# A change to a kernel

A Trainium2 kernel in Tile. Each change is traced through the code before it is run; then its result is given, and at the end why.

## The inputs

From the reference program:

~~~python
D_MODEL = 2048
BATCH = 1
SEQ = 512
DEPTH = 1
GRID_W = 64
CTX_LEN = 256
RWKV_WIDTH = 1024
RWKV_HEAD = 64
RWKV_HEADS = RWKV_WIDTH // RWKV_HEAD
LORA = 64
GN_EPS = 64e-5
ATT_WIDTH = D_MODEL - RWKV_WIDTH
HEAD_DIM = 64
N_HEADS = ATT_WIDTH // HEAD_DIM
KV_HEADS = 4
GROUP = N_HEADS // KV_HEADS
KV_WIDTH = KV_HEADS * HEAD_DIM
WINDOW = 128
BLOCK = 128
ROPE_THETA = 10000.0
NORM_EPS = 1e-6
SHIFT_COLS = 3 * RWKV_WIDTH + 4 * LORA
IN_COLS = SHIFT_COLS + RWKV_WIDTH + ATT_WIDTH + 2 * KV_WIDTH + ATT_WIDTH
kernel_name = "hymba_rwkv7_swa_prefix_dit_block"
_first_inputs = setup_inputs
_narrow_inputs = setup_inputs
~~~

The reference program's inputs, by name, type and shape:

~~~text
x: float32 [1, 512, 2048]
c: float32 [1, 2048]
ctx: float32 [1, 256, 2048]
c_ctx: float32 [2048]
w_ada: float32 [1, 2048, 6144]
b_ada: float32 [1, 6144]
norm_g: float32 [1, 2048]
w_in: float32 [1, 2048, 6912]
mu_shift: float32 [1, 3328]
w0: float32 [1, 2, 1024]
w2: float32 [1, 2, 64, 1024]
a0: float32 [1, 2, 1024]
a2: float32 [1, 2, 64, 1024]
k_k: float32 [1, 1024]
k_a: float32 [1, 1024]
r_k: float32 [1, 16, 64]
ln_x_g: float32 [1, 1024]
ln_x_b: float32 [1, 1024]
q_norm_g: float32 [1, 64]
k_norm_g: float32 [1, 64]
sink: float32 [1, 16]
w_out: float32 [1, 2048, 2048]
~~~

## The kernel

This version passes the check below. Parts that the changes do not touch are left out, as marked.

~~~python
import math
from itertools import chain, islice
from contextlib import ExitStack
import numpy as np
import concourse.bass as bass
import concourse.tile as tile
from concourse import mybir
from concourse._compat import with_exitstack
F32 = mybir.dt.float32
F32R = mybir.dt.float32r
I32 = mybir.dt.int32
BF16 = mybir.dt.bfloat16
AF = mybir.ActivationFunctionType
ALU = mybir.AluOpType
AX = mybir.AxisListType
PSUM = bass.MemoryType.PSUM
DRAM = bass.MemoryType.DRAM
D = 2048
L = 512
C = 256
T = L + C
# ... lines 22 to 28 stand in the diff
    t, lw = [], []
    for d in range(2):
        lw.append(("lwa", d, np.concatenate([lw0 + 64 * d + np.arange(64), la0 + 64 * d + np.arange(64)])))
    for p in range(8):
        t.append(("k", p, k0 + 128 * p + ar))
# ... lines 34 to 44 left out
    for p in range(8):
        t.append(("za", p, za0 + 128 * p + ar))
    return t
COLS = col_tiles()
NT = len(COLS)
# ... lines 50 to 55 stand in the diff
    c["ident"] = np.eye(128, dtype=f)
    bo = np.zeros((128, 128), f)
    bo[:64, :64] = 1
    bo[64:, 64:] = 1
    c["bones"] = bo
# ... lines 61 to 66 left out
            m[64 * h:64 * h + 64, d, 1] = (s <= t) if d == 0 else (s >= t)
    c["mar"] = m.reshape(128, 256)
# ... lines 69 to 88 stand in the diff
    rot = np.zeros((128, 128), f)
    for h in range(8):
# ... lines 91 to 96 left out
    rows = np.repeat(np.arange(L // 64), 64).astype(f)
    cols = np.tile(np.arange(64), L // 64).astype(f)
    inv = f(10000.0) ** (-np.arange(16, dtype=f) / f(16))
    ar, ac = rows[:, None] * inv, cols[:, None] * inv
    ang = np.concatenate([ar, ar, ac, ac], -1)
    c["cos"] = np.tile(np.cos(ang).T, (2, 1)).astype(f)
    c["sin"] = np.tile(np.sin(ang).T, (2, 1)).astype(f)
    i = np.arange(128)[:, None]
    j = np.arange(128)[None, :]
# ... lines 106 to 112 stand in the diff
    g = {k: np.asarray(v) for k, v in i.items()}
    o = {}
    x = np.concatenate([g["x"][0], g["ctx"][0]], 0)
    o["xh"] = x.reshape(6, 128, KC, 128).transpose(2, 1, 0, 3).reshape(KC, 128, T)
    o["cc"] = np.stack([g["c"][0], g["c_ctx"]], -1).reshape(KC, 128, 2).transpose(1, 0, 2)
# ... lines 118 to 129 left out
    par.append(np.tile(g["q_norm_g"][0], 2)[:, None])
    par.append(np.tile(g["k_norm_g"][0], 2)[:, None])
    par.append(np.broadcast_to(g["sink"][0], (128, 16)))
    o["par"] = np.concatenate(par, 1)
    wz = np.stack([g["w2"][0], g["a2"][0]], 1).reshape(2, 2, 64, 8, 128)
    o["wz"] = wz.transpose(3, 2, 0, 1, 4).reshape(8, 64, 512)
    o["wo"] = g["w_out"][0].reshape(KC, 128, KC, 128).transpose(2, 1, 0, 3)
    c = constants()
# ... lines 138 to 143 stand in the diff
for _n, _w in (("mu", 26), ("bsc", 16), ("bsh", 16), ("bga", 16), ("g", 16), ("k_k", 8), ("k_a", 8), ("r_k", 8), ("ln_g", 8),
               ("ln_b", 8), ("a0", 16), ("w0", 16), ("qg", 1), ("kg", 1), ("sink", 16)):
# ... lines 146 to 148 left out
class Body:
# ... lines 150 to 152 left out
    def pool(self, name, stack=None, **kw):
        kw.setdefault("bufs", 1)
        kw.setdefault("reuse_waits", "tile")
        return (stack or self.ctx).enter_context(self.tc.tile_pool(name=name, **kw))
    def t(self, pool, shape, tag, dt=F32, nm=None, **kw):
        self.n += 1
        return pool.tile(list(shape), dt, tag=tag, name=f"{nm or tag}_{self.n}", **kw)
    def run(self):
        nc = self.nc
        self.const_pool = self.pool("const", side="left")
        self.dram = self.pool("scr", space=DRAM, reuse_waits="pool")
# ... lines 164 to 166 left out
    def setup(self):
        nc, a = self.nc, self.a
        cp = self.const_pool
        self.kon = {}
        w = a["kon"].shape[1]
        kon = self.t(cp, (128, w), "kon")
# ... lines 173 to 178 left out
        self.ident = self.kon["ident"]
# ... lines 180 to 189 left out
        v.tensor_scalar(self.b1, self.par["bsc"], 1.0, None, ALU.add)
        v.tensor_scalar(self.h1, self.par["k_a"], 0.5, None, ALU.mult)
        v.tensor_scalar(self.h2, self.par["k_a"], -0.5, 1.0, ALU.mult, ALU.add)
        v.tensor_scalar(self.ha0, self.par["a0"], 0.5, None, ALU.mult)
# ... lines 194 to 201 stand in the diff
        self.dak = [self.t(d, (128, T), f"dak{p}") for p in range(2)]
        self.dav = [self.t(d, (128, T), f"dav{p}") for p in range(2)]
        self.dmix = [self.t(d, (128, L), f"dmix{p}") for p in range(16)]
        self.dlw = [self.t(d, (128, T), f"dlw{p}") for p in range(2)]
        self.dqf = [self.t(d, (128, L), f"dqf{p}") for p in range(8)]
# ... lines 207 to 213 left out
        for _ in range(3):
# ... lines 215 to 219 left out
    def split(self, src, pool, n):
        nc = self.nc
        hi = self.t(pool, (128, n), "whi", F32R, bufs=self.nw)
        lo = self.t(pool, (128, n), "wlo", F32R, bufs=self.nw)
# ... lines 224 to 226 left out
    def phase_a(self):
# ... lines 228 to 231 left out
        keep = self.pool("keep", es, side="left")
        self.ctx_es = ExitStack()
        xctx = self.pool("xctx", self.ctx_es, side="right")
        self.xh, self.xl, self.ch, self.cl = [], [], [], []
        self.xlat, self.xctx = xlat, xctx
        for kc in range(KC):
            self.xh.append(self.t(xlat, (128, L), f"xh{kc}", F32R))
            self.ch.append(self.t(xctx, (128, C), f"ch{kc}", F32R))
        self.lws = [[(self.t(keep, (128, L), f"lwl{d}{i}", F32R), self.t(xctx, (128, C), f"lwc{d}{i}", F32R))
                     for i in range(2)] for d in range(2)]
        es2 = ExitStack()
# ... lines 243 to 248 stand in the diff
        e1 = ExitStack()
# ... lines 250 to 260 stand in the diff
        self.ctx_es.close()
        es2.close()
        self.stage, self.nsh = self.pool("stage2", es, side="left"), 1
        e1 = ExitStack()
# ... lines 265 to 276 stand in the diff
        nc, a = self.nc, self.a
# ... lines 278 to 281 left out
        wk = self.pool("atw", e1, side="right")
        pq = self.pool("psT", e1, space=PSUM)
        self.npt = 2
        part = [self.t(mp, (128, L), f"pa{j}") for j in range(KC)]
        mh, ml, pending = [], [], []
        def halves(x):
            hi, lo = self.t(mp, (128, L), "mh", F32R, bufs=12), self.t(mp, (128, L), "ml", F32R, bufs=12)
            nc.vector.tensor_copy(hi, x)
            nc.any.tensor_tensor(lo, x, hi.bitcast(F32), ALU.subtract)
# ... lines 291 to 299 stand in the diff
            elif h < 3:
                nc.vector.tensor_tensor(part[j], acc, part[j], ALU.add)
            else:
                t = self.t(self.fk, (128, L), "ot", bufs=2)
                nc.vector.tensor_tensor(t, acc, part[j], ALU.add)
                o = self.t(self.fk, (128, L), "oo", bufs=2)
                nc.scalar.activation(o, t, AF.Identity, scale=self.gcol[:, j:j + 1])
                pending.append((j, o))
        def finish():
            j, o = pending.pop(0)
            xt = self.t(self.fk, (128, L), "xr", bufs=2)
            nc.scalar.dma_start(out=xt, in_=a["xh"][j][:, 0:L])
            pt = self.t(pq, (128, 512), "pt", bufs=2)
# ... lines 313 to 321 left out
        self.halves, self.mh = halves, mh
        self.fill = self.gemm(range(KC), range(4), a["wo"], lambda j: self.t(pa, (128, 512), "acc", bufs=2), mms, end,
                              apart=True)
        self.nfilled = 0
        self.attend(wk, pq)
        e1.close()
# ... lines 328 to 337 stand in the diff
        e1.close()
        es.close()
    def lockstep(self):
# ... lines 341 to 346 left out
        sc = self.t(lp, (128, KC, 32), "sc")
# ... lines 348 to 355 left out
        ident = self.ident
# ... lines 357 to 359 left out
        for kc in range(KC):
# ... lines 361 to 372 left out
        ada, s2, xt, wts = {}, {}, {}, {}
        for n, w in (("ada", 256), ("pt", 512)):
            self.t(pp, (128, w), n)
        accl = [self.t(pp, (128, 512), f"accl{j}") for j in range(NLOCK)]
        accc = [self.t(pp, (128, 512), f"accc{j}") for j in range(NLOCK // 2)]
        accc = [accc[j // 2][:, 256 * (j % 2):256 * (j % 2) + 256] for j in range(NLOCK)]
# ... lines 379 to 411 left out
        def turn(kc, i):
            if kc >= KC:
                return
            y, t0, nt = xk[kc][i]
            yv = y.rearrange("p (t c) -> p t c", t=nt)
            nc.vector.tensor_tensor(yv, yv, rstd[:, t0:t0 + nt].unsqueeze(2).to_broadcast([128, nt, 128]), ALU.mult)
            pt = self.t(pp, (128, 512), "pt")[:, :128 * nt]
            for t in range(nt):
                nc.tensor.transpose(pt[:, 128 * t:128 * t + 128], y[:, 128 * t:128 * t + 128], ident)
            xt = self.t(lp, (128, L), "xt", bufs=3)[:, :128 * nt]
            nc.scalar.activation(xt, pt, AF.Identity, scale=s2[kc][:, i:i + 1], bias=s2[kc][:, 2 + i:3 + i])
            hi, lo, pool, tag = ((self.xh, self.xl, self.xlat, "xl"), (self.ch, self.cl, self.xctx, "cl"))[i]
# ... lines 424 to 426 left out
        for kc in range(2):
            for pc in range(4):
                ada_part(kc, pc)
# ... lines 430 to 432 left out
            turn(0, i)
# ... lines 434 to 441 stand in the diff
                    ada_part(kc + 2, 2 * j + 1)
                elif j == 2:
                    mods(kc + 2)
            weights(kc + 2)
        for j in range(NLOCK):
            self.evac(j, accl[j], accc[j])
        es.close()
    def mms(self, pl, pc, hi, lo, kc, cstart=None):
# ... lines 450 to 464 stand in the diff
        raw, parts = [], []
# ... lines 466 to 477 left out
        for i, (j, h) in enumerate(groups):
            load(i + self.nwf - 1)
            part(i + 1)
            if apart or h == hs[0]:
                acc = begin(j)
# ... lines 483 to 493 stand in the diff
                    self.t(ps, (128, 256), "pc") if j < NCTX else None)
        def end(j, acc, h):
            self.evac(j, *acc)
            self.done.add(COLS[j][:2])
        return self.gemm(js, range(4), self.a["wt"], begin,
                         lambda acc, hi, lo, kc, first, last: self.mms(*acc, hi, lo, kc), end)
    def run_fill(self, n):
        for _ in range(n):
            next(self.fill, None)
    def evac(self, j, pl, pc):
        nc = self.nc
        kind, i, _ = COLS[j]
# ... lines 506 to 520 left out
        if kind == "lwa":
            nc.scalar.activation(o[0:64, :], o[0:64, :], AF.Tanh)
            nc.sync.dma_start(out=self.dlw[i], in_=o)
            for m in range(2):
# ... lines 525 to 527 left out
                for st, sl in zip(self.lws[i][m], (slice(0, L), slice(L, T))):
                    nc.scalar.copy(st, w[:, sl])
                    nc.vector.tensor_tensor(st[64:128], w[64:128, sl], st[64:128].bitcast(F32), ALU.subtract)
            return
        dst = {"k": self.dk, "v": self.dv, "ak": self.dak, "av": self.dav, "q": self.dq, "r": self.dr,
# ... lines 533 to 550 stand in the diff
        ntt = n // 128
        gen = lambda nm: self.t(wk, (128, 512), "g", bufs=self.ngen, nm=nm)
# ... lines 553 to 567 stand in the diff
            nc.sync.dma_start(out=w[64 * h:64 * h + 64], in_=self.a["wz"][p])
        s.whi = self.t(wk, (128, 512), "wzh", F32R)
        s.wlo = self.t(wk, (128, 512), "wzl", F32R)
        nc.scalar.copy(s.whi, w)
        nc.gpsimd.tensor_tensor(s.wlo, w, s.whi.bitcast(F32), ALU.subtract)
# ... lines 573 to 577 left out
        for t in range(ntt):
            nc.tensor.matmul(pn[:, 2 * t:2 * t + 2], lhsT=sq[:, 128 * t:128 * t + 128], rhs=self.sel2, start=True,
                             stop=True)
        ssq = self.t(wk, (128, 8), "ssq")[:, :2 * ntt]
        nc.vector.tensor_scalar(ssq, pn[:, 0:2 * ntt], 1e-24, None, ALU.max)
        yield
# ... lines 584 to 593 stand in the diff
        nc.vector.scalar_tensor_tensor(s.kk, s.k, kkp, pk[:, :n], ALU.mult, ALU.mult)
        yield
    def pipeline(self, units, wk, ps, nfill):
        n = len(units)
        pr = None
        st = {}
        nar = self.nar
        left = nfill
        for i in range(n + 2):
            if i < n:
                p, seg = units[i]
                need = {("r", p)} if seg else {("k", p), ("v", p)}
                while not need <= self.done:
                    self.run_fill(1)
                    left -= 1
            m = left // (n + 2 - i)
            left -= m
            def scan():
                u = st.pop(i - 2)
                yield from self.scan(u, wk, ps)
                if u.seg == 2:
                    yield from self.rwkv_out(u.p, u.pr, wk, ps)
            def prep():
                nonlocal pr
                p, seg = units[i]
                if seg < 2:
                    pr = type("Pair", (), {})()
# ... lines 621 to 626 stand in the diff
            parts = [("solve", key, chain(self.solve(st[i - 1], wk, ps), self.levels(st[i - 1], wk, ps))
                      if 0 < i <= n else no())]
            if nar > 2:
                parts += [("scan", key, a), ("prep", key, b)]
                if i == n:
                    while ("q", 7) not in self.done:
                        self.run_fill(1)
                        m -= 1
                    norms = self.norms(wk, ps)
# ... lines 636 to 642 stand in the diff
        n = max(nfill, 1)
# ... lines 644 to 650 stand in the diff
                        break
                    self.cnt2[nm, key] = self.cnt2.get((nm, key), 0) + 1
            if f <= nfill:
                self.run_fill(1)
        for nm, key, g in parts:
# ... lines 656 to 659 left out
    def prep(self, s, p, pr, seg, wk, ps):
        nc = self.nc
        s.p, s.pr, s.seg = p, pr, seg
        lat = seg > 0
        nf = 2 if lat else 1
        n = 256
        s.t0 = {0: (0, 0), 1: (0, 256), 2: (256, 0)}[seg]
        tmp = lambda tag, shape=(128, n), **kw: self.t(wk, shape, tag, **kw)
# ... lines 668 to 675 stand in the diff
            th = []
            for m, bias in ((0, self.hw0), (1, self.ha0)):
                pz = pt("pz")[:, :n]
                i = 128 * (2 * d + m)
                nc.tensor.matmul(pz, lhsT=pr.whi[:, i:i + 128], rhs=self.lws[d][m][1 - lat][:, o], start=True, stop=False)
# ... lines 681 to 687 left out
            nc.vector.tensor_tensor_scan(sg, self.kon["rm"], sg, 0.0, ALU.mult, ALU.add)
# ... lines 689 to 704 left out
            if seg == 2:
                nc.gpsimd.tensor_tensor(pr.kds[:, o], pr.kds[:, o], kd, ALU.add)
            nc.vector.scalar_tensor_tensor(a, a, 1.0, kk, ALU.add, ALU.mult)
            nc.vector.scalar_tensor_tensor(bk[:, d, :, d, :], ch(a), -0.5, ip, ALU.mult, ALU.mult)
            nc.vector.tensor_tensor(kr[:, d, :, 0, :], ch(kk), pex, ALU.mult)
# ... lines 710 to 715 stand in the diff
        for c0 in range(0, 4, cpb):
            for e in range(2):
                pa = pt("pa")
                pav = pa.rearrange("p (c d f t) -> p c d f t", c=cpb, d=2, f=nf)
                for c in range(c0, c0 + cpb):
                    for d in range(2):
                        nc.tensor.matmul(pav[:, c - c0, d], lhsT=bk[H[e], d, c], rhs=kr[H[e], d, c], start=True,
                                         stop=True)
                m = mar if lat else mar[:, :, 0:1, :]
                nc.vector.tensor_tensor(s.ar[:, e, c0:c0 + cpb].rearrange("p c d f t -> p c (d f) t"),
                                        pav.rearrange("p c d f t -> p c (d f) t"),
# ... lines 727 to 733 stand in the diff
            for d in range(2):
                for c in range(4):
                    o = 64 * (4 * d + c)
                    nc.tensor.transpose(pk[:, o:o + 64], bk[H[e], d, c], self.ident[H[e], H[e]])
            nc.scalar.copy(s.kb[:, :, e], pk.rearrange("p (d c t) -> p d c t", d=2, c=4))
# ... lines 739 to 843 stand in the diff
            for d in range(2):
                nc.tensor.matmul(pq[H[d], m], lhsT=self.z64[H[d], m], rhs=self.r64[H[d], m], start=True, stop=True,
                                 tile_position=(64 * d, 64 * d))
        nc.scalar.copy(q_.rearrange("p e c t -> p (e c) t"), pq)
        yield
    def scan(self, s, wk, ps):
        nc = self.nc
        p, pr, seg = s.p, s.pr, s.seg
# ... lines 852 to 858 stand in the diff
        if lat:
# ... lines 860 to 890 stand in the diff
            for e in range(2):
                for d in range(2):
                    es = slice(64 * e, 64 * e + 64)
                    nc.tensor.matmul(pw[H[d], es], lhsT=s.q[H[d], e, cs[d], :], rhs=ur[H[d], es], start=True,
                                     stop=True, tile_position=(64 * d, 64 * d))
# ... lines 896 to 899 left out
            if not (seg == 2 and last):
                pd = pu_("pd").rearrange("p (d v) -> p d v", d=2)
                for d in range(2):
                    for e in range(2):
                        nc.tensor.matmul(pd[H[e], d], lhsT=s.kb[:, d, e, cs[d], :], rhs=s.uv[:, cs[d], d, e, :],
                                         start=True, stop=True, tile_position=(0, 64 * e))
# ... lines 906 to 913 stand in the diff
                        nc.tensor.matmul(pyv[H[c % 2], c // 2, 64 * e:64 * e + 64], lhsT=s.ar[:, e, cs[d], d, 1, :],
                                         rhs=s.uv[:, cs[d], d, e, :], start=False,
                                         stop=seg == 2 and last and e == 1 and d == 1, skip_group_check=True,
                                         tile_position=(0, 64 * (c % 2)))
                if seg == 2 and last:
                    break
            if last and seg == 1:
                s2 = pr.mid = self.t(wk, (128, 2, 64), "smid")
            else:
                s2 = self.t(wk, (128, 2, 64), "sm", bufs=2)
# ... lines 924 to 932 stand in the diff
                    nc.sync.dma_start(out=self.dmf[p], in_=s2)
            st = s2
            yield
    def rwkv_out(self, p, s, wk, ps):
        nc = self.nc
        gen = lambda nm: self.t(wk, (128, 512), "g", bufs=self.ngen, nm=nm)
        g = lambda x: x.rearrange("p (g v) -> p g v", g=8)
        bc = lambda x: x.unsqueeze(2).to_broadcast([128, 8, 64])
        py = s.py
# ... lines 942 to 955 left out
        for _ in range(4):
            yield
        pt = self.t(ps, (128, 512), "pu", bufs=self.npu, nm="pyt")
# ... lines 959 to 961 left out
        nc.scalar.activation(o, pt, AF.Identity, scale=self.par["ln_g"][:, p:p + 1], bias=self.par["ln_b"][:, p:p + 1])
# ... lines 963 to 974 left out
        ntt = n // 128
# ... lines 976 to 1049 left out
        self.vt = self.t(wk, (128, 6, 4, 64), "vt")
        self.khi, self.klo = [None] * 4, [None] * 4
    def keys(self, j, wk, ps):
        nc = self.nc
        for e in range(2):
# ... lines 1055 to 1057 left out
            hi = self.t(wk, (128, T), f"khi{j}{e}", F32R)
            lo = self.t(wk, (128, T), f"klo{j}{e}", F32R)
# ... lines 1060 to 1066 left out
        for t0, nt in ((0, 4), (4, 2)):
            pv = self.t(ps, (128, 512), "pt", bufs=self.npt)
# ... lines 1069 to 1074 left out
    def queries(self, hp, wk, ps):
# ... lines 1076 to 1082 left out
        qs = self.t(wk, (128, 2, L), "aqs", F32R, bufs=2)
        nc.scalar.copy(qs, q2)
        nc.gpsimd.tensor_tensor(qs[64:128], q2[64:128], qs[64:128].bitcast(F32), ALU.subtract)
        self.qs[hp] = qs
# ... lines 1087 to 1100 stand in the diff
        for hp, b in self.attention(wk, ps):
            if hp is not None:
                for _ in q:
                    pass
# ... lines 1105 to 1114 left out
    def attention(self, wk, ps):
        nc = self.nc
        todo = None
        for hp in range(8):
# ... lines 1119 to 1127 left out
            for b in range(4):
# ... lines 1129 to 1132 left out
                sp = self.t(ps, (128, 1280), "psc")
# ... lines 1134 to 1168 left out
        pt = self.t(wk, (128, 1280), "apt", bufs=2).rearrange("p (m q) -> p m q", q=128)
# ... lines 1170 to 1193 left out
        on = self.t(wk, (128, 4, 2, 64), "ao")
# ... lines 1195 to 1212 left out
        for sc in scs:
# ... lines 1214 to 1253 left out
~~~

## The check

Each version is built for the chip and then run in the instruction-level simulator with its race detector on. The run must end, and the outputs must be finite and agree with the reference within bounds. A version can fail by a data race, a semaphore race, a deadlock, NaN or inf, wrong values, a read of memory that it has not written, or a refusal by the build. The simulator fills memory that was never written with NaN and refuses most reads of bytes that still belong to an earlier tile. Tile gives a tile its slot at its first write; tiles of one tag take their slots in the order in which the code first writes them, while other ready work may be reordered; a deadlock over slots is found when the kernel is built. The race detector takes semaphore waits and drains, with what follows from them, as order. Queue order serves between TensorE's matmuls and transposes, except in the row-tile case below; on another engine it does not order a compute instruction's write after an earlier compute instruction's read, whatever the distance. It also counts as data races, when nothing orders them, two engines on one PSUM bank and 32-partition quadrant, reads included; two matmuls from different row tiles of one tiling mode into one bank and quadrant; and two Pool instructions in which different Q7 cores both read or both write the same 16 partitions, the cores being counted from each operand's start partition. A wait on an engine's compute instruction covers its earlier compute instructions. Most reads of SBUF or PSUM bytes last written under another tensor's name are refused, padding included.

## Change 1, to the kernel above

~~~diff
--- before.py
+++ after.py
@@ -22,7 +22,7 @@
 KC = D // 128
 KAPPA = math.exp(-0.5)
 NEG = -1.0e30
-SPEED = {"gate": 1.0, "norm": 1.0, "solve": 1.3, "prep": 1.3, "scan": 1.0, "both": 1.05}
+SPEED = ({"solve": 1, "prep": 1, "both": 1, "gate": 1}, {"solve": 1.6, "prep": 1.6, "scan": 1, "norm": 1})
 def col_tiles():
     r0, k0, v0, lw0, la0, z0, q0, ak0, av0, za0 = 0, 1024, 2048, 3072, 3200, 3328, 4352, 5376, 5632, 5888
     ar = np.arange(128)
@@ -50,6 +50,7 @@
 NCTX = 22
 NLOCK = 4
 MU_KINDS = ("lwa", "k", "v", "r")
+BLOCKS = ((0, 0), (1, 0), (0, 1), (1, 1))
 def constants():
     f = np.float32
     c = {}
@@ -69,20 +70,15 @@
     rm = np.ones((128, 256), f)
     rm[:, ::64] = 0
     c["rm"] = rm
-    i16 = np.zeros((128, 32), f)
-    i64 = np.zeros((128, 160), f)
-    for p in range(128):
-        first = p < 64
-        if (p % 32 < 16) == first:
-            i16[p, p % 32] = 1
-        a = (p % 64 < 32) == first
-        if a:
-            i64[p, p % 64] = 1
-            i64[p, 128 + p % 32] = 1
-        else:
-            i64[p, 64 + p % 64] = 1
-    c["i16"], c["i64"] = i16, i64
     return c
+def unit_rows():
+    f = np.float32
+    x0 = np.zeros((4, 4, 8, 8, 32), f)
+    for j in range(4):
+        for g in range(4):
+            for k in range(8):
+                x0[j, g, :, k, 4 * k + g] = 1
+    return x0.reshape(128, 8, 32)
 def attention_constants():
     f = np.float32
     c = {}
@@ -106,7 +102,7 @@
     c["mprev"] = np.where(j >= i, 0, NEG).astype(f)
     c["mnext"] = np.where(j <= i, 0, NEG).astype(f)
     return c
-CONST_NAMES = ("ident", "bones", "mar", "rm", "i16", "i64")
+CONST_NAMES = ("ident", "bones", "mar", "rm")
 ATT_NAMES = ("rot", "cos", "sin", "mprev", "mnext")
 def layout(i):
     f = np.float32
@@ -138,6 +134,7 @@
     o["kon"] = np.concatenate([c[n] for n in CONST_NAMES], 1)
     c = attention_constants()
     o["kat"] = np.concatenate([c[n] for n in ATT_NAMES], 1)
+    o["x0"] = unit_rows()
     return {k: np.ascontiguousarray(v) for k, v in o.items()}
 PAR = {}
 _o = 0
@@ -194,8 +191,6 @@
         v.tensor_scalar(self.hw0, self.par["w0"], 0.5, None, ALU.mult)
         self.qg = self.t(cp, (128, 1), "qg8")
         v.tensor_scalar(self.qg, self.par["qg"], 0.125, None, ALU.mult)
-        self.i32 = self.t(cp, (128, 32), "i32")
-        v.tensor_reduce(self.i32, self.ident.rearrange("p (b r) -> p r b", b=4), AX.X, ALU.add)
         d = self.dram
         self.dk = [self.t(d, (128, T), f"dk{p}") for p in range(8)]
         self.dv = [self.t(d, (128, T), f"dv{p}") for p in range(8)]
@@ -243,6 +238,8 @@
         self.stage, self.nsh = self.pool("stage", es2, side="left"), 2
         self.lockstep()
         self.done = {("k", 0), ("v", 0)}
+        self.zero = self.t(keep, (1, 128), "zero", BF16)
+        nc.gpsimd.memset(self.zero, 0.0)
         self.dmf = [self.t(self.dram, (128, 2, 64), f"dmf{p}") for p in range(8)]
         self.sel2 = self.kon["bones"].rearrange("p (h c) -> p h c", h=2)[:, :, 0]
         self.nunit, self.cnt, self.cnt2 = 0, {}, {}
@@ -250,11 +247,11 @@
         ps = self.pool("psA", e1, space=PSUM)
         wk = self.pool("cwk", self.ctx_es, side="right")
         pq = self.pool("psB", e1, space=PSUM)
-        self.npt, self.npu, self.nper, self.nar, self.ngen, self.ntm = 2, 1, 2, 2, 1, 1
-        self.qmats(wk, self.nper)
+        self.npt, self.npu, self.nar, self.ngen, self.ntm = 2, 1, 2, 1, 1
+        self.qmats(wk)
         self.fill = self.project(range(NLOCK, NCTX), ps)
         self.gate_steps = self.gate_cols(wk, pq)
-        self.pipeline([(p, 0) for p in range(8)], wk, pq, (NCTX - NLOCK) * 16)
+        self.pipeline([(p, 0) for p in range(8)], wk, pq, (NCTX - NLOCK) * 48)
         for _ in self.gate_steps:
             pass
         e1.close()
@@ -265,12 +262,12 @@
         wk = self.pool("lwk", e1, side="right")
         ps = self.pool("psA2", e1, space=PSUM)
         pq = self.pool("psB2", e1, space=PSUM)
-        self.npt, self.npu, self.nper, self.nar, self.ngen, self.ntm = 2, 2, 2, 3, 2, 1
-        self.qmats(wk, self.nper)
+        self.npt, self.npu, self.nar, self.ngen, self.ntm = 2, 2, 3, 2, 1
+        self.qmats(wk)
         self.fill = self.project(range(NCTX, NT), ps)
         units = [(p, seg) for p in range(8) for seg in (1, 2)]
-        self.run_fill(16)
-        self.pipeline(units, wk, pq, (NT - NCTX - 1) * 16)
+        self.run_fill(48)
+        self.pipeline(units, wk, pq, (NT - NCTX - 1) * 48)
         e1.close()
         es.close()
     def phase_b(self):
@@ -291,9 +288,9 @@
             mh.append(hi)
             ml.append(lo)
         def mms(acc, hi, lo, kc, first, last):
-            nc.tensor.matmul(acc, lhsT=hi, rhs=mh[kc], start=first, stop=False)
-            nc.tensor.matmul(acc, lhsT=hi, rhs=ml[kc], start=False, stop=False)
-            nc.tensor.matmul(acc, lhsT=lo, rhs=mh[kc], start=False, stop=last)
+            for n, (w, m) in enumerate(((hi, mh), (hi, ml), (lo, mh))):
+                nc.tensor.matmul(acc, lhsT=w, rhs=m[kc], start=first and n == 0, stop=last and n == 2)
+                yield
         def end(j, acc, h):
             if h == 0:
                 nc.scalar.copy(part[j], acc)
@@ -328,10 +325,10 @@
         e1 = ExitStack()
         self.fk = self.pool("fin", e1, side="right")
         pq = self.pool("psO", e1, space=PSUM)
-        while self.nfilled < 16 * KC:
+        while self.nfilled < 48 * KC:
             self.run_fill(1)
             self.nfilled += 1
-            if pending and self.nfilled % 4 == 2:
+            if pending and self.nfilled % 12 == 6:
                 finish()
         while pending:
             finish()
@@ -434,8 +431,9 @@
         for kc in range(KC):
             whi, wlo = wts.pop(kc)
             for j in range(NLOCK):
-                self.mms(accl[j], accc[j], whi[:, 128 * j:128 * j + 128], wlo[:, 128 * j:128 * j + 128], kc,
-                         cstart=(kc == 0 and j % 2 == 0))
+                for _ in self.mms(accl[j], accc[j], whi[:, 128 * j:128 * j + 128], wlo[:, 128 * j:128 * j + 128], kc,
+                                  cstart=(kc == 0 and j % 2 == 0)):
+                    pass
                 if j < 2:
                     turn(kc + 1, j)
                     ada_part(kc + 2, 2 * j)
@@ -450,15 +448,12 @@
         nc = self.nc
         st, sp = kc == 0, kc == KC - 1
         cst = st if cstart is None else cstart
-        nc.tensor.matmul(pl, lhsT=hi, rhs=self.xh[kc], start=st, stop=False)
-        if pc is not None:
-            nc.tensor.matmul(pc, lhsT=hi, rhs=self.ch[kc], start=cst, stop=False, skip_group_check=True)
-        nc.tensor.matmul(pl, lhsT=hi, rhs=self.xl[kc], start=False, stop=False)
-        if pc is not None:
-            nc.tensor.matmul(pc, lhsT=hi, rhs=self.cl[kc], start=False, stop=False, skip_group_check=True)
-        nc.tensor.matmul(pl, lhsT=lo, rhs=self.xh[kc], start=False, stop=sp)
-        if pc is not None:
-            nc.tensor.matmul(pc, lhsT=lo, rhs=self.ch[kc], start=False, stop=sp, skip_group_check=True)
+        for n, (w, x, c) in enumerate(((hi, self.xh, self.ch), (hi, self.xl, self.cl), (lo, self.xh, self.ch))):
+            nc.tensor.matmul(pl, lhsT=w, rhs=x[kc], start=st and n == 0, stop=sp and n == 2)
+            if pc is not None:
+                nc.tensor.matmul(pc, lhsT=w, rhs=c[kc], start=cst and n == 0, stop=sp and n == 2,
+                                 skip_group_check=True)
+            yield
     def gemm(self, tiles, hs, w, begin, mms, end, apart=False):
         nc = self.nc
         groups = [(j, h) for h in hs for j in tiles] if apart else [(j, h) for j in tiles for h in hs]
@@ -483,11 +478,13 @@
             hi, lo = parts.pop(0)
             for k in range(4):
                 last = (apart or h == hs[-1]) and k == 3
-                mms(acc, hi[:, 128 * k:128 * k + 128], lo[:, 128 * k:128 * k + 128], 4 * h + k,
-                    (apart or h == hs[0]) and k == 0, last)
-                if last:
-                    end(j, acc, h)
-                yield
+                n = 0
+                for _ in mms(acc, hi[:, 128 * k:128 * k + 128], lo[:, 128 * k:128 * k + 128], 4 * h + k,
+                             (apart or h == hs[0]) and k == 0, last):
+                    n += 1
+                    if last and n == 3:
+                        end(j, acc, h)
+                    yield
     def project(self, js, ps):
         def begin(j):
             return (self.t(ps, (128, 512), "pl", bufs=2),
@@ -533,18 +530,17 @@
                "zr": self.dzr, "za": self.dza}[kind][i]
         n = T if pc is not None else L
         nc.scalar.dma_start(out=dst, in_=o[:, :n])
-    def qmats(self, pool, n):
-        nc = self.nc
-        self.lev = []
-        for i in range(n):
-            h, r = self.t(pool, (128, 8, 32), f"lh{i}"), self.t(pool, (128, 8, 32), f"lr{i}")
-            nc.gpsimd.memset(h, 0.0)
-            nc.gpsimd.tensor_copy(r, self.kon["i16"].unsqueeze(1).to_broadcast([128, 8, 32]))
-            self.lev.append((h, r))
+    def qmats(self, pool):
+        nc = self.nc
         self.r64, self.z64 = self.t(pool, (128, 8, 64), "r64"), self.t(pool, (128, 8, 64), "z64")
-        i64 = self.kon["i64"]
-        for x, d0, d1 in ((self.r64, i64[:, 0:64], i64[:, 0:64]), (self.z64, i64[:, 64:128], i64[:, 64:128])):
-            nc.gpsimd.tensor_copy(x, d0.unsqueeze(1).to_broadcast([128, 8, 64]))
+        for x, rows in ((self.r64, (0, 3)), (self.z64, (1, 2))):
+            nc.gpsimd.memset(x, 0.0)
+            for i in rows:
+                r = slice(32 * i, 32 * i + 32)
+                nc.gpsimd.tensor_copy(x[r, :, 32 * (i % 2):32 * (i % 2) + 32],
+                                      self.ident[r, r].unsqueeze(1).to_broadcast([32, 8, 32]))
+        self.nraw = self.t(pool, (128, 31, 32), "nraw")
+        nc.gpsimd.memset(self.nraw, 0.0)
     def pair(self, s, p, wk, ps, lat):
         nc = self.nc
         n, off = (L, 0) if lat else (C, L)
@@ -553,15 +549,16 @@
         s.lat, s.n, s.off = lat, n, off
         s.k = self.t(wk, (128, n), "k")
         nc.sync.dma_start(out=s.k, in_=self.dk[p][:, off:off + n])
-        s.v = self.t(wk, (128, n + 64), "v")
-        nc.gpsimd.memset(s.v[:, 0:64], 0.0)
-        nc.sync.dma_start(out=s.v[:, 64:64 + n], in_=self.dv[p][:, off:off + n])
+        s.v = self.t(wk, (128, n), "v")
+        nc.sync.dma_start(out=s.v, in_=self.dv[p][:, off:off + n])
+        self.n += 1
+        s.vt = self.t(self.dram, (n, 128), f"vt{self.n}")
         if lat:
             s.r = self.t(wk, (128, n), "r")
             nc.sync.dma_start(out=s.r, in_=self.dr[p])
             s.kds = self.t(wk, (128, n), "kds")
             s.py = None
-            s.mf = self.t(wk, (128, 2, 64), "mf", bufs=2)
+            s.mf = self.t(wk, (128, 2, 64), "mf")
             nc.sync.dma_start(out=s.mf, in_=self.dmf[p])
         w = gen("wz")
         for h in range(2):
@@ -584,10 +581,17 @@
         inv = self.rsqrt(wk, ssq, 2 * ntt)
         for _ in range(4):
             yield
+        pv = self.t(ps, (128, 512), "pt", bufs=self.npt, nm="pv")[:, :n]
+        for t in range(ntt):
+            nc.tensor.transpose(pv[:, 128 * t:128 * t + 128], s.v[:, 128 * t:128 * t + 128], self.ident)
+        vt = gen("vt")[:, :n]
+        nc.scalar.copy(vt, pv)
+        nc.sync.dma_start(out=s.vt.rearrange("(t q) c -> q t c", q=128), in_=vt.rearrange("q (t c) -> q t c", c=128))
+        yield
         s.kk = self.t(wk, (128, n), "kk")
         pk = self.t(ps, (128, 512), "pt", bufs=self.npt, nm="pinv")
         for t in range(ntt):
-            ix = self.t(wk, (128, 128), "invx", bufs=2)
+            ix = self.t(wk, (128, 128), "invx")
             nc.scalar.copy(ix.rearrange("p (h c) -> p h c", h=2),
                                   inv[:, 2 * t:2 * t + 2].unsqueeze(2).to_broadcast([128, 2, 64]))
             nc.tensor.transpose(pk[:, 128 * t:128 * t + 128], ix, self.ident)
@@ -621,6 +625,13 @@
                     yield from self.pair(pr, p, wk, ps, seg > 0)
                 st[i] = type("Unit", (), {})()
                 yield from self.prep(st[i], p, pr, seg, wk, ps)
+                if nar > 2:
+                    yield from self.stacks(st[i], wk, ps)
+            def late():
+                yield from a
+                yield from b
+                if i < n:
+                    yield from self.stacks(st[i], wk, ps)
             key = (units[0][1] > 0, i % 2)
             no = lambda: iter(())
             a, b = scan() if i >= 2 else no(), prep() if i < n else no()
@@ -636,7 +647,7 @@
                 if i >= n:
                     parts.append(("norm", key, islice(norms, 20) if i == n else norms))
             else:
-                parts += [("both", key, chain(a, b)), ("gate", key, islice(self.gate_steps, 7))]
+                parts += [("prep", key, b), ("both", key, late()), ("gate", key, islice(self.gate_steps, 7))]
             self.weave(parts, m)
     def weave(self, parts, nfill):
         count = {}
@@ -644,7 +655,7 @@
         for f in range(1, n + 1):
             for nm, key, g in parts:
                 total = self.cnt.get((nm, key), 24)
-                while count.get(nm, 0) * n < f * total * SPEED[nm]:
+                while count.get(nm, 0) * n < f * total * SPEED[key[0]][nm]:
                     count[nm] = count.get(nm, 0) + 1
                     if next(g, self) is self:
                         count[nm] = 10 ** 9
@@ -668,8 +679,8 @@
         pt = lambda nm: self.t(ps, (128, 512), "pt", bufs=self.npt, nm=nm)
         ch = lambda x: x.rearrange("p (c t) -> p c t", t=64)
         H = (slice(0, 64), slice(64, 128))
-        kr = s.kr = tmp("kr", (128, 2, 4, nf, 64), bufs=self.nar)
-        bk = tmp("bk", (128, 2, 4, 2, 64))
+        kr = s.kr = tmp("kr", (128, 2, 4, nf, 64), bufs=3)
+        bk = s.bk = tmp("bk", (128, 2, 4, 2, 64))
         s.pc = tmp("pc", (128, 2, 4), bufs=4)
         for d in range(2):
             o = slice(s.t0[d], s.t0[d] + n)
@@ -710,6 +721,14 @@
             if lat:
                 nc.gpsimd.tensor_tensor(kr[:, d, :, 1, :], ch(pr.r[:, o]), pin, ALU.mult)
             yield
+    def stacks(self, s, wk, ps):
+        nc = self.nc
+        p, pr, seg, kr, bk = s.p, s.pr, s.seg, s.kr, s.bk
+        lat = seg > 0
+        nf = 2 if lat else 1
+        tmp = lambda tag, shape, **kw: self.t(wk, shape, tag, **kw)
+        pt = lambda nm: self.t(ps, (128, 512), "pt", bufs=self.npt, nm=nm)
+        H = (slice(0, 64), slice(64, 128))
         s.ar = tmp("ar", (128, 2, 4, 2, nf, 64), bufs=self.nar)
         cpb = 512 // (2 * nf * 64)
         mar = self.kon["mar"].rearrange("p (d f t) -> p d f t", d=2, f=2)
@@ -727,7 +746,7 @@
                                         m.rearrange("p d f t -> p (d f) t").unsqueeze(1).to_broadcast(
                                             [128, cpb, 2 * nf, 64]), ALU.mult)
                 yield
-        self.relay_out(s)
+        self.relay_out(s, wk)
         s.kb = tmp("kb", (128, 2, 2, 4, 64), bufs=self.nar)
         for e in range(2):
             pk = pt("pkb")
@@ -739,105 +758,80 @@
             yield
         s.uv = tmp("uv", (128, 4, 2, 2, 64), bufs=self.nar)
         for d in range(2):
-            pv = pt("pv")
-            for c in range(4):
-                t = s.t0[d] + 64 * c
-                if d == 0:
-                    nc.tensor.transpose(pv[:, 128 * c:128 * c + 128], pr.v[:, t:t + 128], self.ident)
-                else:
-                    nc.tensor.transpose(pv[H[0], 128 * c:128 * c + 128], pr.v[:, t + 64:t + 128], self.ident)
-            nc.scalar.copy(s.uv[H[1 - d], :, d], pv[H[1 - d]].rearrange("p (c e t) -> p c e t", c=4, e=2))
-            yield
+            nc.sync.dma_start(out=s.uv[H[1 - d], :, d].rearrange("q c e v -> q c (e v)"),
+                              in_=pr.vt[s.t0[d]:s.t0[d] + 256].rearrange("(c q) w -> q c w", q=64))
+        yield
         if seg == 2:
             rr = self.t(wk, (128, 512), "g", bufs=self.ngen, nm="rr")
             nc.vector.scalar_tensor_tensor(rr, pr.r, self.par["r_k"][:, p:p + 1], pr.kds, ALU.mult, ALU.mult)
             pb_ = pt("pbon")
             nc.tensor.matmul(pb_, lhsT=self.kon["bones"], rhs=rr, start=True, stop=True)
             pr.bv = self.t(wk, (128, 512), "bv", bufs=2)
-            nc.vector.tensor_tensor(pr.bv, pb_, pr.v[:, 64:64 + L], ALU.mult)
+            nc.vector.tensor_tensor(pr.bv, pb_, pr.v, ALU.mult)
             yield
-    def relay_out(self, s):
+    def relay_out(self, s, wk):
         nc = self.nc
         self.n += 1
-        s.it, s.iy = (self.t(self.dram, (2, 2, 2, 8, 16, 16), f"{x}{self.n}") for x in ("it", "iy"))
-        for d in range(2):
-            for q in range(2):
-                for h in range(2):
-                    o = 32 * q + 16 * h
-                    src = s.ar[64 * d + o:64 * d + o + 16, :, :, d, 0, o:o + 16].rearrange("s e c t -> s (e c) t")
-                    nc.sync.dma_start(out=s.it[d, h, q].rearrange("m s t -> s m t"), in_=src)
+        s.it = self.t(self.dram, (4, 8, 32, 32), f"it{self.n}")
+        s.iw = self.t(self.dram, (4, 8, 4, 8, 32), f"iw{self.n}")
+        s.x = self.t(wk, (128, 8, 32), "xi", bufs=2)
+        nt = self.t(wk, (128, 256), "th0", bufs=self.ntm, nm="nt").rearrange("p (m t) -> p m t", m=8)
+        nc.sync.dma_start(out=s.x, in_=self.a["x0"])
+        for j, (d, q) in enumerate(BLOCKS):
+            r, o = slice(64 * d + 32 * q, 64 * d + 32 * q + 32), 32 * q
+            src = s.ar[r, :, :, d, 0, o:o + 32].rearrange("s e c t -> s (e c) t")
+            if d:
+                nc.vector.transpose(nt[r], src)
+                src = nt[r]
+            nc.sync.dma_start(out=s.it[j].rearrange("m s t -> s m t"), in_=src)
+        for j in range(4):
+            nc.sync.dma_start(out=self.nraw[32 * j:32 * j + 8], in_=s.it[j][:, 0:31])
     def solve(self, s, wk, ps):
         nc, v = self.nc, self.nc.vector
-        flat = lambda y: y.rearrange("d h q m s t -> (d h q m) s t")
-        s.lh, s.lr = self.lev[self.nunit % len(self.lev)]
-        self.nunit += 1
-        ab = self.t(wk, (64, 16, 16), "xu")
-        ai = self.t(wk, (64, 16, 16), "ai")
-        nc.sync.dma_start(out=ai[0:32], in_=flat(s.it)[0:32])
-        nc.sync.dma_start(out=ab[32:64], in_=flat(s.it)[32:64])
-        v.tensor_copy(ai[32:64], ab[32:64].rearrange("p a b -> p b a"))
-        x = self.t(wk, (64, 16, 16), "xi")
-        tm = self.t(wk, (64, 64), "xtmp")
-        nc.gpsimd.memset(x, 0.0)
-        nc.gpsimd.memset(x.rearrange("p a b -> p (a b)")[:, 0::17], 1.0)
-        yield
-        for i in range(15):
-            m, w = 15 - i, i + 1
-            tv = tm[:, :m * w].rearrange("p (a b) -> p a b", a=m)
-            v.tensor_tensor(tv, ai[:, i, i + 1:16].unsqueeze(2).to_broadcast([64, m, w]),
-                            x[:, i, 0:w].unsqueeze(1).to_broadcast([64, m, w]), ALU.mult)
-            v.tensor_tensor(x[:, i + 1:16, 0:w], x[:, i + 1:16, 0:w], tv, ALU.add)
-            yield
-        xt = self.t(wk, (64, 16, 16), "xu")
-        v.tensor_copy(xt, x.rearrange("p a b -> p b a"))
-        for d in range(2):
-            for h in range(2):
-                o = 32 * d + 16 * h
-                nc.sync.dma_start(out=flat(s.iy)[o:o + 16], in_=(x, xt)[h][o:o + 16])
-        for d in range(2):
-            for q in range(2):
-                for h in range(2):
-                    o = 64 * d + 32 * q + 16 * h
-                    nc.sync.dma_start(out=(s.lh if h == d else s.lr)[o:o + 16, :, 16 * h:16 * h + 16],
-                                      in_=s.iy[d, h, q].rearrange("m s t -> s m t"))
+        nb, x = self.t(wk, (128, 31, 32), "nb"), s.x
+        flat = lambda y: y.rearrange("p s t -> p (s t)")
+        v.stream_shuffle(flat(nb), flat(self.nraw), [p % 8 for p in range(32)])
+        yield
+        tm = self.t(wk, (128, 80), "xtmp")
+        for i in range(31):
+            m, w = i // 4 + 1, 31 - i
+            if m < 2:
+                for k in range(m):
+                    v.scalar_tensor_tensor(x[:, k, i + 1:], nb[:, i, i + 1:], x[:, k, i:i + 1], x[:, k, i + 1:],
+                                           ALU.mult, ALU.add)
+            else:
+                tv = tm[:, :m * w].rearrange("p (a b) -> p a b", a=m)
+                v.tensor_tensor(tv, x[:, 0:m, i].unsqueeze(2).to_broadcast([128, m, w]),
+                                nb[:, i, i + 1:].unsqueeze(1).to_broadcast([128, m, w]), ALU.mult)
+                v.tensor_tensor(x[:, 0:m, i + 1:], x[:, 0:m, i + 1:], tv, ALU.add)
+            if i % 4 == 3:
+                yield
+        for j in range(4):
+            nc.sync.dma_start(out=s.iw[j].rearrange("k g m b -> (g m) k b"), in_=x[32 * j:32 * j + 32])
+        qt = self.t(wk, (128, 8, 32), "qt")
+        for j, (d, q) in enumerate(BLOCKS):
+            r = slice(64 * d + 32 * q, 64 * d + 32 * q + 32)
+            o = (self.z64 if d == q else self.r64)[r, :, 32 * q:32 * q + 32]
+            nc.sync.dma_start(out=o if q else qt[r], in_=s.iw[j].rearrange("k g m b -> (k g) m b"))
+            if q == 0:
+                nc.vector.transpose(o, qt[r])
         yield
     def levels(self, s, wk, ps):
         nc = self.nc
-        R = [slice(32 * i, 32 * i + 32) for i in range(4)]
         H = (slice(0, 64), slice(64, 128))
         bank = lambda nm, w: self.t(ps, (128, 512), "lv", nm=nm)[:, :8 * w].rearrange(
             "p (m t) -> p m t", m=8)
-        z = self.t(wk, (128, 8, 32), "zz")
-        qd = self.t(wk, (128, 8, 32), "qd")
         q_ = s.q = self.t(wk, (128, 2, 4, 64), "qq", bufs=2)
         pz = bank("plz", 32)
-        for m in range(8):
-            e, c = m // 4, m % 4
-            for i in range(4):
-                nc.tensor.matmul(pz[R[i], m], lhsT=s.ar[R[i], e, c, i // 2, 0, R[i % 2]], rhs=s.lh[R[i], m],
-                                 start=True, stop=True, tile_position=(32 * i, 32 * i))
-        nc.vector.tensor_tensor(z, pz, self.i32.unsqueeze(1).to_broadcast([128, 8, 32]), ALU.add)
-        yield
-        pq = bank("plq", 32)
-        for m in range(8):
-            for i in range(4):
-                l, r = (s.lr, z) if i in (0, 3) else (z, s.lr)
-                nc.tensor.matmul(pq[R[i], m], lhsT=l[R[i], m], rhs=r[R[i], m], start=True, stop=True,
-                                 tile_position=(32 * i, 32 * i))
-        nc.vector.tensor_copy(qd, pq)
-        nc.scalar.copy(self.r64[R[1], :, 32:64], pq[R[1]])
-        nc.scalar.copy(self.r64[R[2], :, 0:32], pq[R[2]])
-        yield
-        pz = bank("plz", 32)
+        A, B = [slice(96 * d, 96 * d + 32) for d in range(2)], [slice(32 + 32 * d, 64 + 32 * d) for d in range(2)]
+        C = [slice(32 * d, 32 * d + 32) for d in range(2)]
         for m in range(8):
             e, c = m // 4, m % 4
             for d in range(2):
-                k = R[3 * d]
-                nc.tensor.matmul(pz[H[d], m], lhsT=s.ar[k, e, c, d, 0, :], rhs=qd[k, m], start=True, stop=True,
-                                 tile_position=(96 * d, 64 * d))
+                nc.tensor.matmul(pz[B[d], m], lhsT=s.ar[A[d], e, c, d, 0, C[1 - d]], rhs=self.z64[A[d], m, C[d]],
+                                 start=True, stop=True, tile_position=(96 * d, 32 + 32 * d))
         for d in range(2):
-            nc.vector.tensor_tensor(self.z64[H[d], :, R[d]], pz[H[d]],
-                                    self.kon["i64"][H[d], 128:160].unsqueeze(1).to_broadcast([64, 8, 32]), ALU.add)
+            nc.scalar.copy(self.z64[B[d], :, C[d]], pz[B[d]])
         yield
         pq = bank("plq", 64)
         for m in range(8):
@@ -852,7 +846,7 @@
         lat = seg > 0
         if seg == 1:
             pr.py = self.t(ps, (128, 512), "py", bufs=1)
-            z = pr.v[0:1, 0:64].bitcast(BF16)
+            z = self.zero
             for t in range(4):
                 nc.tensor.matmul(pr.py[:, 128 * t:128 * t + 128], lhsT=z, rhs=z, start=t == 0, stop=False,
                                  skip_group_check=True)
@@ -860,31 +854,29 @@
             pyv = pr.py.rearrange("p (t w) -> p t w", t=4)
         H = (slice(0, 64), slice(64, 128))
         pu_ = lambda nm: self.t(ps, (128, 512), "pu", bufs=self.npu, nm=nm)[:, :128]
-        bm = self.sel2.unsqueeze(2).to_broadcast([128, 2, 64])
+        sc = self.t(wk, (128, 4, 2), "sc4")
+        nc.gpsimd.memset(sc[:, 0:1, 0:1], 1.0)
+        nc.gpsimd.tensor_copy(sc[:, 1:4, 0], s.pc[:, 0, 0:3])
+        nc.gpsimd.tensor_copy(sc[:, :, 1], s.pc[:, 1, ::-1])
         st = pr.mid if seg == 2 else pr.mf if lat else None
         for i in range(4):
             cs = (i, 3 - i)
             last = i == 3
-            sc = (None if i == 0 else s.pc[:, 0, i - 1:i], s.pc[:, 1, cs[1]:cs[1] + 1])
             pu = pu_("pu")
             for e in range(2):
                 for d in range(2):
                     nc.tensor.matmul(pu[H[d], 64 * e:64 * e + 64], lhsT=s.ar[H[1 - d], e, cs[d], d, 0, :],
                                      rhs=s.uv[H[1 - d], cs[d], d, e, :], start=e == 0, stop=st is None and e == 1,
                                      skip_group_check=True, tile_position=(64 * (1 - d), 64 * d))
-            mb = None
             if st is not None:
-                mb = self.t(wk, (128, 2, 2, 64), "mb", bufs=2)
-                for d in range(2):
-                    src = st[:, d].unsqueeze(1).to_broadcast([128, 2, 64])
-                    if sc[d] is None:
-                        nc.vector.tensor_tensor(mb[:, d], src, bm, ALU.mult)
-                    else:
-                        nc.vector.scalar_tensor_tensor(mb[:, d], src, sc[d], bm, ALU.mult, ALU.mult)
-                for d in range(2):
-                    nc.tensor.matmul(pu[H[d]], lhsT=s.kr[:, d, cs[d], 0, :], rhs=mb[:, d], start=False, stop=True,
-                                     skip_group_check=True, tile_position=(0, 64 * d))
-            ur = self.t(wk, (128, 128), "ur", bufs=2)
+                sd = self.t(wk, (128, 2, 64), "sd", bufs=2)
+                nc.vector.tensor_tensor(sd, st, sc[:, i].unsqueeze(2).to_broadcast([128, 2, 64]), ALU.mult)
+                for e in range(2):
+                    for d in range(2):
+                        nc.tensor.matmul(pu[H[d], 64 * e:64 * e + 64], lhsT=s.kr[H[e], d, cs[d], 0, :],
+                                         rhs=sd[H[e], d], start=False, stop=e == 1, skip_group_check=True,
+                                         tile_position=(64 * e, 64 * d))
+            ur = self.t(wk, (128, 128), "ur")
             nc.vector.tensor_copy(ur, pu)
             yield
             pw = pu_("pw")
@@ -906,8 +898,10 @@
             if lat:
                 for d in range(2):
                     c = cs[d] + s.t0[d] // 64
-                    nc.tensor.matmul(pyv[H[c % 2], c // 2], lhsT=s.kr[:, d, cs[d], 1, :], rhs=mb[:, d], start=False,
-                                     stop=False, skip_group_check=True, tile_position=(0, 64 * (c % 2)))
+                    for e in range(2):
+                        nc.tensor.matmul(pyv[H[c % 2], c // 2, 64 * e:64 * e + 64], lhsT=s.kr[H[e], d, cs[d], 1, :],
+                                         rhs=sd[H[e], d], start=False, stop=False, skip_group_check=True,
+                                         tile_position=(64 * e, 64 * (c % 2)))
                 for e in range(2):
                     for d in range(2):
                         c = cs[d] + s.t0[d] // 64
@@ -924,9 +918,7 @@
             if st is None:
                 nc.vector.tensor_copy(s2, pd)
             else:
-                for d in range(2):
-                    nc.vector.scalar_tensor_tensor(s2[:, d], st[:, d], 1.0 if sc[d] is None else sc[d], pd[:, d],
-                                                   ALU.mult, ALU.add)
+                nc.vector.tensor_tensor(s2, sd, pd, ALU.add)
             if last:
                 nc.vector.tensor_scalar(s2[:, 0], s2[:, 0], s.pc[:, 0, 3:4], None, ALU.mult)
                 if not lat:
@@ -1087,14 +1079,14 @@
         yield
     def attend(self, wk, ps):
         self.qs = {}
-        quarter = 4 * KC
+        quarter = 12 * KC
         def fill_to(n):
             while self.nfilled < min(n, quarter * (len(self.mh) // 4)):
                 self.run_fill(1)
                 self.nfilled += 1
         self.attention_setup(wk)
         for _ in chain(self.keys(0, wk, ps), self.queries(0, wk, ps)):
-            fill_to(self.nfilled + 1)
+            fill_to(self.nfilled + 3)
         q = iter(())
         more = self.keys(1, wk, ps)
         n0, c, half, steps = self.nfilled, 0, 88, 160
~~~

### Trace

1. Hunks in order.
- `SPEED`: becomes a pair of dicts, indexed by `key[0]`.
- `BLOCKS`, `unit_rows`, input `x0` are added; `i16`, `i64`, `i32` are removed.
- `self.zero`: BF16 (1,128), memset on Pool; it replaces `pr.v[0:1, 0:64]` in `scan`.
- Fill counts go from 16 to 48 per tile; `mms` becomes a generator of 3 steps.
- `qmats`: `r64`, `z64` built by memset and `ident` blocks; `nraw` (128,31,32) zeroed.
- `pair`: `s.v` loses its pad; DRAM `s.vt` is written through PSUM tag `pt` and tag `g`; `mf`, `invx` go to one slot.
- `pipeline`: `stacks` split from `prep`; `late()`; `kr` bufs=3.
- `stacks`, `relay_out`: `s.uv` by DMA; `it`, `iw`, `xi`, `nt` (tag `th0`), `nraw`.
- `solve`, `levels`: 32-wide solve; one matmul stage into bank `lv`.
- `scan`: `sc4`, `sd` replace `mb`; the `kr` matmuls into `pu` and `py` are split by `e` with new `tile_position`; `ur` one slot.
- `attend`: `quarter` 12·KC, `fill_to` step 3.

2. Counts. One tile is 4 `h` × 4 `k` × 3 yields = 48, matching `* 48`. Phase b: 16 tiles × 4 × 4 × 3 = 768 = `48 * KC`; a quarter is 192 = `12 * KC`. `end` runs at `n == 3`, and each `mms` step emits its matmul before its `yield`, so all three are traced first. `lockstep` drains the generator with `for _ in self.mms(...)`. The counts agree.

3. Does `SPEED[key[0]][nm]` miss a name? With context units `key[0]` is False: solve, prep, both, gate are all in dict 0. With latent units: solve, scan, prep, norm are all in dict 1. In the context phase `b` is shared by "prep" and `late()`; the two advance it in turn and never at once, and `stacks` follows `yield from b`, so `st[i].bk` exists.

4. First reads. `nraw` is memset whole, so `stream_shuffle` over partitions `32j + p % 8` meets written bytes, rows 0:8 being DMA data from `s.it[j][:, 0:31]`. `nt[r]` is written for d=1 only and read there only. `qt[r]` is written for q=0 and read under `if q == 0`. `sc4`: `[:, 0, 0]` memset, `[:, 1:4, 0]` and `[:, :, 1]` copied, which is all 8 columns. `self.zero` is (1,128) BF16, the shape the old bitcast gave. `s.vt` is written whole in `pair` before `stacks` reads `t0:t0+256`, at most 512 = L.

5. `tm` size: `m * w` with `m = i//4 + 1`, `w = 31 - i`: i=4 gives 54, i=12 gives 4×19 = 76, i=16 gives 5×15 = 75, i=30 gives 8. The peak 76 fits in 80.

6. `r64`/`z64` blocks. Identity sits in `r64` rows 0:32 cols 0:32 and rows 96:128 cols 32:64, and in `z64` rows 32:64 cols 32:64 and rows 64:96 cols 0:32. `solve` writes `z64` rows 0:32 cols 0:32, `r64` rows 32:64 cols 32:64, `r64` rows 64:96 cols 0:32, `z64` rows 96:128 cols 32:64. `levels` writes `z64` rows 32:64 cols 0:32 and rows 64:96 cols 32:64. No identity block is overwritten.

7. `levels` matmuls: d=0 is row tile 0 into partitions 32:64, d=1 is row tile 96 into partitions 64:96. Different row tiles share the bank, but each quadrant has one row tile. `plq` is unchanged, with `H[d]` tied to row tile `64*d`. Only ScalarE now reads `pz`.

8. The Pool copies in `qmats` read `ident[r, r]` and write `x[r]` after a full memset of `x`. The two memset/copy pairs overlap in bytes, which Tile orders by dependency. The two `r64` copies touch disjoint partitions. The `sc4` writes all start at partition 0, so the cores match.

9. `pu` in `scan`: do two row tiles of one mode meet in one bank and quadrant? First block: `tile_position=(64 * (1 - d), 64 * d)` into `pu[H[d], ...]`, 64×64 mode. Partitions 0:64 get row tile 64, partitions 64:128 get row tile 0. In the passing code the second block had `lhsT=s.kr[:, d, ...]`, 128 rows, at `(0, 64 * d)`, which is another tiling mode.

10. The new second block, taken when `st is not None`, has `lhsT=s.kr[H[e], d, cs[d], 0, :]`, `rhs=sd[H[e], d]`, `tile_position=(64 * e, 64 * d)`, also 64×64 mode. For i=0:
- e=0, d=0: row tile 0, partitions 0:64, cols 0:64.
- e=0, d=1: row tile 0, partitions 64:128, cols 0:64.
- e=1, d=0: row tile 64, partitions 0:64, cols 64:128.
- e=1, d=1: row tile 64, partitions 64:128, cols 64:128.

The first and third write quadrants 0 and 1 of one bank from row tiles 0 and 64; the second and fourth do the same on quadrants 2 and 3. `pu` is one (128,512) tile, one bank.

11. Does a wait order them? The e=0, d=0 matmul waits for `sd` from VectorE. That wait can order it after the first block only if `sd` follows those matmuls, and `sd` depends on `st` and `sc`, not on this trip's `pu`. Between the e=0 and e=1 matmuls stands one matmul and no other engine's instruction; both read the same `sd` and `kr`, so no wait on TensorE completion arises from data. Tile gives two TensorE instructions in one bank queue order only, and the check does not accept queue order across row tiles of one tiling mode in one bank and quadrant. The Trainium skill, "PSUM — Partial Sum Buffer", states that different row tiles may not use one bank at the same time, that software must synchronise them, and that disjoint columns of a bank and quadrant still collide. The pair is unordered on every schedule.

12. When is it reached? Context units have `lat` False, so `st` is None at i=0; `st = s2` then makes it set at i=1. The first `scan`, unit (0,0) at pipeline step 2, runs the new block at trips 1, 2 and 3.

13. `py` has the same pattern: `tile_position=(64 * e, 64 * (c % 2))` into `pyv[H[c % 2], c // 2, 64*e:...]`, with e=0 and e=1 back to back. Row tiles 0 and 64 hit the same two quadrants of bank `py`. This is met later, in the latent phase.

14. Build risks that come earlier. `ur`, `mf`, `invx` at one slot: each tile's readers are traced before the next write of the tag. `nt` takes the single `th0` slot and `vt` a `g` slot; the other users of those tags are left out. SBUF gains `nraw` and `nb` at 3968 bytes each and a third context `kr` at 2048, against the removed `lev`, `zz`, `qd`, `mb`; the total cannot be formed. The 3-D `vector.transpose` operands are 32 partitions with 32-wide blocks, the size VectorE handles.

15. Weighing. No printed line forces a build refusal or a slot deadlock, and the indices of steps 2 to 8 close. The row-tile conflict in `pu` (steps 10 to 12) is certain on every schedule and is met in the first scan, before `py` and before any output comparison. The forecast is a PSUM bank data race between the `e=0` and `e=1` matmuls.

Verdict before the run: it fails with a data race (chance of passing: 6 in 100).

### Result

The version failed with a data race.

~~~text
PsumBankConflict: PSUM bank conflict (core 0): PE WRITE(pu_689_2970) and the earlier PE WRITE(pu_689_2970) both use PSUM bank 7, partitions 0-31, and nothing orders them: the earlier instruction is PE instruction #1346 and engine PE is only synchronized with PE instructions through #1331. PSUM collision: two Tensor Engine matmuls from different row tiles (stationary operands at SBUF partitions 64 and 0, tiling mode 64x64) write the same PSUM bank quadrant (partitions 0-63 and 0-63) without ordering. The PE array runs different row tiles of one tiling mode concurrently; on trn2 this is NRT error 1004 (PSUM_COLLISION) at 4 or more fp32 columns per matmul and silently wrong sums at 1-2 columns.
Prior Instruction I-2973 :  PE Matmult out=[dt.float32@pu_689_2970_set+64:[[512, 64], [1, 64]]] in=[dt.float32@uv_556_2116_set+65856:[[1024, 64], [1, 64]], dt.float32@ar_542_2023_set+66176:[[1024, 64], [1, 64]]] start_tensor_calc=False stop_tensor_calc=False tile_size=(64, 64) tile_position=(64, 0) 
Current Instruction I-2977 :  PE Matmult wait:S[DVE_49]>=363 out=[dt.float32@pu_689_2970_set:[[512, 64], [1, 64]]] in=[dt.float32@sd_690_2975_set:[[128, 64], [1, 64]], dt.float32@kr_521_1924_set+64:[[512, 64], [1, 64]]] start_tensor_calc=False stop_tensor_calc=False tile_size=(64, 64) tile_position=(0, 0) 
~~~

## Trying a fix

Steps 9 to 11 found it: `pu`, bank 7, row tiles 64 and 0 in mode 64x64. I-2973 is the first block's `e=1, d=0`; I-2977 is the new `kr` matmul `e=0, d=0`, synchronized only through #1331. Masked 128-row products cure `pu` and step 13's `pyv`, without extra banks.

~~~diff
--- before.py
+++ after.py
@@ -859,4 +859,5 @@
         nc.gpsimd.tensor_copy(sc[:, 1:4, 0], s.pc[:, 0, 0:3])
         nc.gpsimd.tensor_copy(sc[:, :, 1], s.pc[:, 1, ::-1])
+        bm = self.sel2.unsqueeze(2).to_broadcast([128, 2, 64])
         st = pr.mid if seg == 2 else pr.mf if lat else None
         for i in range(4):
@@ -870,11 +871,11 @@
                                      skip_group_check=True, tile_position=(64 * (1 - d), 64 * d))
             if st is not None:
-                sd = self.t(wk, (128, 2, 64), "sd", bufs=2)
-                nc.vector.tensor_tensor(sd, st, sc[:, i].unsqueeze(2).to_broadcast([128, 2, 64]), ALU.mult)
-                for e in range(2):
-                    for d in range(2):
-                        nc.tensor.matmul(pu[H[d], 64 * e:64 * e + 64], lhsT=s.kr[H[e], d, cs[d], 0, :],
-                                         rhs=sd[H[e], d], start=False, stop=e == 1, skip_group_check=True,
-                                         tile_position=(64 * e, 64 * d))
+                mb = self.t(wk, (128, 2, 2, 64), "mb")
+                for d in range(2):
+                    nc.vector.scalar_tensor_tensor(mb[:, d], st[:, d].unsqueeze(1).to_broadcast([128, 2, 64]),
+                                                   sc[:, i, d:d + 1], bm, ALU.mult, ALU.mult)
+                for d in range(2):
+                    nc.tensor.matmul(pu[H[d]], lhsT=s.kr[:, d, cs[d], 0, :], rhs=mb[:, d], start=False, stop=True,
+                                     skip_group_check=True, tile_position=(0, 64 * d))
             ur = self.t(wk, (128, 128), "ur")
             nc.vector.tensor_copy(ur, pu)
@@ -899,8 +900,6 @@
                 for d in range(2):
                     c = cs[d] + s.t0[d] // 64
-                    for e in range(2):
-                        nc.tensor.matmul(pyv[H[c % 2], c // 2, 64 * e:64 * e + 64], lhsT=s.kr[H[e], d, cs[d], 1, :],
-                                         rhs=sd[H[e], d], start=False, stop=False, skip_group_check=True,
-                                         tile_position=(64 * e, 64 * (c % 2)))
+                    nc.tensor.matmul(pyv[H[c % 2], c // 2], lhsT=s.kr[:, d, cs[d], 1, :], rhs=mb[:, d], start=False,
+                                     stop=False, skip_group_check=True, tile_position=(0, 64 * (c % 2)))
                 for e in range(2):
                     for d in range(2):
@@ -919,5 +918,6 @@
                 nc.vector.tensor_copy(s2, pd)
             else:
-                nc.vector.tensor_tensor(s2, sd, pd, ALU.add)
+                for e in range(2):
+                    nc.vector.tensor_tensor(s2[H[e]], mb[H[e], :, e], pd[H[e]], ALU.add)
             if last:
                 nc.vector.tensor_scalar(s2[:, 0], s2[:, 0], s.pc[:, 0, 3:4], None, ALU.mult)
~~~

The `kr` products again use all 128 rows, as in the passing kernel, so no two row tiles of one mode meet in `pu` or `py`. The mask keeps each head's block, and the state update reads those blocks. One `mb` slot takes 1024 bytes, the same as two `sd` slots, so space should hold. The 32-wide solve, the DRAM relays and the latent phase have not yet been checked to the end and may hide a second fault. Chance of passing: 80 in 100.

The patched version passed the check.

The patched version passed: the printed race is gone and no other was found. It was not run on a chip. The patch cures the fault and adds no order only for the check. It gives up the split of the `kr` products by `e` and the single scaling of `st`. One `mb` slot also makes the next trip's write wait for its readers, the `kr` matmuls into `py` among them; two `sd` slots did not ask for that wait. The `pyv` hunk was not tested alone.

## Why change 1 failed

The rule comes from the message and agrees with the Trainium skill, "PSUM — Partial Sum Buffer": unsynchronised matmuls from different row tiles of one tiling mode may not write one bank and quadrant, even at disjoint columns. Before the change the `kr` matmul spanned all 128 rows, another tiling mode than 64×64. A chip is at risk too: at 64 columns per matmul the skill page gives error 1004.

The trace in hindsight. Steps 9 to 11 decided it: the `kr` block had become 64×64, and step 11 saw that the `sd` wait does not order it after the first block. Step 15 named the wrong pair: "between the `e=0` and `e=1` matmuls". The reported pair is earlier, the `ar`/`uv` matmul e=1, d=0 against the `kr`/`sd` matmul e=0, d=0. The `kr` row of 512 and offset 64 fit step 12's context unit at i=1; unit (0,0) is likely. The pair of step 10 and the `py` conflict of step 13 follow from the code but were not reported before the run stopped; the patched version has neither. Step 14 is too wide in saying that the other users of `th0` and `g` are left out: the users `wz` and `rr` of tag `g` are printed. It also left the space total unformed; the build went through, which settles space and slot deadlock. Step 1 is wrong that `levels` has "one matmul stage into bank `lv`": two remain, `plz` and `plq`, and step 7 treats both; the verdict does not rest on it.

To carry over. When a 128-row matmul is split into 64-row tiles, list row tile, tiling mode and output quadrants for every matmul into that PSUM bank, the unchanged ones just before it included. For each same-mode pair with different row tiles on one quadrant, find a wait or an explicit drain that covers the earlier matmul, or give the two different banks or one row tile, or put them in different tiling modes, as the patch does.
